# A change to a kernel

A Trainium2 kernel in raw Bass. Each change is traced through the code before it is run; then its result is given, and at the end why.

## The inputs

From the reference program:

~~~python
D_MODEL = 1024
BATCH = 1
SEQ = 512
DEPTH = 2
N_MIXERS = 2
HEAD_DIM = 128
N_MAIN_HEADS = 12
N_MEM_HEADS = 4
N_MEM = 256
INNER = (N_MAIN_HEADS + N_MEM_HEADS) * HEAD_DIM
MAIN_W = N_MAIN_HEADS * HEAD_DIM
MEM_W = N_MEM_HEADS * HEAD_DIM
RET_KEY_DIM = HEAD_DIM // 2
BLOCK_Q = 128
RET_CHUNK = 128
ROPE_BASE = 10000.0
EPS = 1e-6
NEG = -1e30
FOX_IN = 3 * MAIN_W + N_MAIN_HEADS + MEM_W + INNER
RET_IN = 2 * N_MAIN_HEADS * RET_KEY_DIM + MAIN_W + MEM_W + INNER
N_FOX = len(range(0, DEPTH, N_MIXERS))
N_RET = len(range(1, DEPTH, N_MIXERS))
DEPTH_2 = 1
CHUNK = 64
CONV_A_GROUPS = 8
CONV_A_GROUP_DIM = D_MODEL // 16
CONV_A_DIM = CONV_A_GROUPS * CONV_A_GROUP_DIM
CONV_A_WIDTH = 3
DN_HEADS = 4
DN_HEAD_DIM = D_MODEL // 8
DN_DIM = DN_HEADS * DN_HEAD_DIM
DN_CONV_WIDTH = 4
MIX_DIM = CONV_A_DIM + DN_DIM
IN_PROJ_DIM = 3 * CONV_A_DIM + 4 * DN_DIM + 2 * DN_HEADS
N_GROUPS = 4
EXPERTS_PER_GROUP = 8
N_EXPERTS = N_GROUPS * EXPERTS_PER_GROUP
TOP_K = 2
def setup_inputs(seed=0):
    out = dict(first_inputs(seed))
    for name, value in second_inputs(seed + 1).items():
        if name != "x":
            out[name + "_2"] = value
    return out
def setup_inputs(seed=0):
    import zlib
    import numpy as np
    out = dict(_drawn_inputs(seed))
    spreads = {}
    factors = {'mem_norm_g': 6.966}
    for name, (base, spread) in spreads.items():
        noise = np.random.default_rng([zlib.crc32(name.encode()), seed]).standard_normal(out[name].shape)
        drawn = base * np.exp(spread * noise) if base else spread * noise
        out[name] = __import__('jax').numpy.asarray(drawn.astype(out[name].dtype))
    for name, factor in factors.items():
        out[name] = (out[name] * factor).astype(out[name].dtype)
    return out
~~~

## The kernel

This version passes the check below. Parts that the changes do not touch are left out, as marked.

~~~python
import concourse.bass as bass
from concourse import mybir
from contextlib import ExitStack
F32 = mybir.dt.float32
F32R = mybir.dt.float32r
I32 = mybir.dt.int32
ALU = mybir.AluOpType
ACT = mybir.ActivationFunctionType
AX = mybir.AxisListType
P = 128
S = 512
D = 1024
NT = S // P
KD = D // P
# ... lines 15 to 17 left out
MAIN_W, MEM_W = NMAIN * HD, NMEM * HD
INNER = MAIN_W + MEM_W
NEG = -1e30
# ... lines 21 to 25 left out
C_END = C_LVL + NLVL * P
V_DNCONV, V_ACONV, V_ANORM, V_DNNORM, V_END = 0, 48, 60, 64, 65
N_F, N_BA, N_R, N_END = 0, 12, 20, 56
PANEL = 2048
RAW, SPLIT = 2, 3
NG, EPG = 4, 8
NE = NG * EPG
FF = 512
# ... lines 34 to 40 stand in the diff
def panel_order():
    order = []
    for e in range(NE + 1):
# ... lines 44 to 117 left out
def panel_weights(pn, g):
    L, kind = pn["layer"], pn["kind"]
    if kind == "o":
        r0 = MAIN_W + 256 * pn["g"] if pn["g"] < 2 else 256 * (pn["g"] - 2)
# ... lines 122 to 146 left out
def packed_panel(np, pn, g):
    rows = panel_weights(pn, g)
    return np.concatenate([np.concatenate(r, axis=1) if isinstance(r, list) else r for r in rows], axis=1)
def program(nc, A, out):
# ... lines 151 to 202 left out
    with ExitStack() as ctx:
        top = [16512]
        def at(name, shape, dt=F32, offset=None):
            size = 4
            for n in shape[1:]:
                size *= n
            if offset is None:
                offset = top[0]
                top[0] += (size + 31) // 32 * 32
            t = nc.alloc_sbuf_tensor_at(name, shape, dt, offset=offset)
            return t, offset
        cst, _ = at("cst", [P, C_END])
        x, _ = at("x", [P, NT, D])
        gbc, o_gbc = at("gbc", [P, D])
        rope, _ = at("rope", [P, 2, S], offset=o_gbc)
        wn_raw, _ = at("wn_raw", [P, KD, N_END])
        wn_hi, _ = at("wn_hi", [P, KD, N_END], F32R)
        wn_lo, _ = at("wn_lo", [P, KD, N_END], F32R)
        st_, _ = at("stats", [P, 256])
        w_hi, o_w = at("w_hi", [P, SPLIT, PANEL], F32R)
        w_lo, _ = at("w_lo", [P, SPLIT, PANEL], F32R)
        w_raw, _ = at("w_raw", [P, RAW, PANEL])
        hT_hi, o_hT = at("hT_hi", [P, KD, S], F32R)
        hT_lo, _ = at("hT_lo", [P, KD, S], F32R)
        aux, o_aux = at("aux", [P, 2, 2, S])
        gbx, _ = at("gbx", [P, D], offset=o_aux)
        junk, _ = at("junk", [P, D], offset=o_hT + 24576)
        qT, o_q = at("qT", [P, 2, 2, S])
        kT, _ = at("kT", [P, 2, 2, S])
        v, _ = at("v", [P, 2, NT, 256])
        mT_hi, _ = at("mT_hi", [P, KD, NM], F32R, offset=o_q)
        mT_lo, _ = at("mT_lo", [P, KD, NM], F32R, offset=o_q + 4 * KD * NM)
        zs, o_z = at("zs", [P, 2, 2, S])
        kvS, _ = at("kvS", [P, 2 * NMEM * NM], offset=o_z)
        oT_hi, _ = at("oT_hi", [P, 2, 2, S], F32R)
        oT_lo, _ = at("oT_lo", [P, 2, 2, S], F32R)
        kmT, _ = at("kmT", [P, NMEM, NM])
        vm, _ = at("vm", [P, 2, MEM_W])
        sc1, _ = at("sc1", [P, 4 * NM], offset=top[0] - 8192)
        sc1_b, _ = at("sc1_b", [P, NM], offset=top[0] - 4096)
        sc, o_s = at("sc", [P, 2, S])
        pT, _ = at("pT", [P, 2, S])
        og, _ = at("og", [P, S])
        tz, _ = at("tz", [P, S])
        assert top[0] + 2048 <= nc.sbuf_usable_end
        negc, _ = at("negc", [NMAIN, S], offset=top[0])
        xn, _ = at("xn", [P, 2, D], offset=o_s)
        sq, o_sq = at("sq", [P, S], offset=o_s + 4096)
        rt, _ = at("rt", [P, S], offset=top[0])
        gbr = aux[:].rearrange("p a b s -> p (a b) s")
        gq, _ = at("gq", [P, 4, S], offset=o_q)
        gk, _ = at("gk", [P, 4, S], offset=o_q + 8192)
        gv, _ = at("gv", [P, 4, S], offset=o_q + 16384)
        gz, _ = at("gz", [P, 4, S], offset=o_q + 24576)
        ya_hi, _ = at("ya_hi", [P, 4, S], F32R, offset=o_q + 32768)
        ya_lo, _ = at("ya_lo", [P, 4, S], F32R, offset=o_q + 40960)
        o_f = o_q + 49152
        hb, _ = at("hb", [P, 2, S], offset=o_f)
        sg, _ = at("sg", [P, 2, 520], offset=o_f + 4096)
        tz2, _ = at("tz2", [P, S], offset=o_f + 8256)
        sq2, _ = at("sq2", [P, 4, S], offset=o_f + 10304)
        gT, _ = at("gT", [4, S], offset=o_f)
        vn, _ = at("vn", [P, 4, S], offset=o_f)
        kg, _ = at("kg", [P, 4, S], offset=o_f + 8192)
        kd = gv
        dt_, _ = at("dt", [P, S], offset=o_f + 16384)
        dT, _ = at("dT", [P, S], offset=o_f + 18432)
        dt2, _ = at("dt2", [P, S], offset=o_hT + 16384)
        dT2, _ = at("dT2", [P, S], offset=o_hT + 18432)
        dts, dTs = (dt_, dt2), (dT, dT2)
        bt, _ = at("bt", [P, 2, S], offset=o_gbc)
        bt2, _ = at("bt2", [P, 2, S], offset=o_f + 16384)
# ... lines 275 to 280 stand in the diff
        U, _ = at("U", [P, 4, S], offset=o_hT + 16384)
        LT, _ = at("LT", [P, 4, S], offset=o_hT + 24576)
        nw, iT, ob = T_, LT, gk
        SS, _ = at("SS", [P, 2, S], offset=o_hT + 16384)
        vnw, _ = at("vnw", [P, 2, S], offset=o_hT + 16384 + 4096)
        yb_hi, _ = at("yb_hi", [P, 4, S], F32R, offset=o_hT)
        yb_lo, _ = at("yb_lo", [P, 4, S], F32R, offset=o_hT + 8192)
        vecs = st_[:, 140:140 + V_END]
# ... lines 289 to 297 stand in the diff
        mT, _ = at("mT", [P, 2, 256], offset=o_hT + 6144)
# ... lines 299 to 307 stand in the diff
        junk_r, _ = at("junk_r", [P, D], offset=o_s + 8192)
        def xn_t(n, t):
            return xn[:, t % 2, :] if t < 2 or n == 3 else xn_b[:, t - 2, :]
        def tile_bank(n, t, hf):
            return PB[(2 * t + hf) % 4 if n == 3 else 2 + hf]
# ... lines 313 to 322 stand in the diff
            fld[name] = rb[:, c0:c0 + NT * n].rearrange("p (t n) -> p t n", t=NT)
            c0 += NT * n
        def col(n):
            nonlocal c0
            c0 += n
            return rb[:, c0 - n:c0]
        gmx, gpm, m0, m1, gp, de, gsum = [col(4) for _ in range(7)]
        rk, ovk, ek, qk_, blk, tq = [col(8) for _ in range(6)]
        cnt, ovc, ovi, ove = [col(32) for _ in range(4)]
# ... lines 332 to 338 stand in the diff
        nea = gs[:, 192:196]
        ngn = gs[:, 196:212]
        logf = st_[:, 0:48]
# ... lines 342 to 351 left out
        PJ = [ctx.enter_context(nc.psum_tensor(f"PJ{i}", [P, D], F32)) for i in range(2)]
        PB = [ctx.enter_context(nc.psum_tensor(f"PB{i}", [P, S], F32)) for i in range(4)]
        PS, PT, PO = PB[0:2], PB[2], PB[3]
        def sem(name):
            return ctx.enter_context(nc.semaphore(name))
# ... lines 357 to 416 left out
                             "g_tup")]
        g_nmm, g_nw, g_imm, g_iT, g_eg, g_qd, g_vmm, g_vne, g_omm, g_oe, g_smm, g_se = [
            sem(n) for n in ("g_nmm", "g_nw", "g_imm", "g_iT", "g_eg", "g_qd", "g_vmm", "g_vne", "g_omm", "g_oe",
# ... lines 420 to 426 stand in the diff
        (r_mm, r_g, r_e, r_E, r_rk, r_dst, r_ov, r_tab, r_sc, r_ix, r_i2, r_set) = [
            sem(n) for n in ("r_mm", "r_g", "r_e", "r_E", "r_rk", "r_dst", "r_ov", "r_tab", "r_sc",
                             "r_ix", "r_i2", "r_set")]
# ... lines 430 to 438 stand in the diff
        v_ch = sem("v_ch")
        def ret_first(k):
            return k - 4 * units[k]["h"] - units[k]["i"]
# ... lines 442 to 456 left out
        def gain_wait(eng, n):
            eng.wait_ge(s_gain, 16 * n)
# ... lines 459 to 461 left out
        gains_before = [1, 1, 1, 2, 3, 3, 4, 5]
# ... lines 463 to 467 left out
        def _(sp):
            sp.dma_start(xn[:], A["mem"].rearrange("(t p) d -> p t d", p=P)).then_inc(s_mem, 16)
            sp.dma_start(cst[:], A["cst"]).then_inc(s_cst, 16)
            sp.dma_start(x[:], A["x"].rearrange("(t p) d -> p t d", p=P)).then_inc(s_x, 16)
            kv_back = [n for n, pn in enumerate(panels) if pn["layer"] == 1][0]
            for n, pn in enumerate(panels):
                if n == kv_back:
                    sp.wait_ge(v_done, 16)
                    sp.wait_ge(s_kv, 16)
# ... lines 477 to 480 left out
                if n == 1:
                    sp.dma_start(wn_raw[:], A["wn"].rearrange("(k p) n -> p k n", p=P)).then_inc(s_const, 16)
                    sp.dma_start(fb, A["rows"].broadcast_to([P, 20])).then_inc(s_const, 16)
                    sp.dma_start(vecs, A["vecs"]).then_inc(s_const, 16)
                    sp.dma_start(rowc, A["rowc"].broadcast_to([P, R_END])).then_inc(s_const, 16)
                if n >= RAW:
                    sp.wait_ge(hi_done, pieces[n - RAW])
                    sp.wait_ge(lo_done, pieces[n - RAW])
                sp.dma_start(w_raw[:, n % RAW, :], A["w_all"][n]).then_inc(raw_full[n % RAW], 16)
            def load_panel(e, j, n, full):
                one = slice(e, e + 1) if isinstance(e, int) else bass.ds(e, 1)
                sp.dma_start(m_slot(n), A["w_moe"][one, j].rearrange("o p n -> p (o n)")).then_inc(full, 16)
            sp.wait_ge(y_fin, 4)
            sp.wait_ge(mm_done, gdn_step)
            for n, (e, j) in enumerate(PANELS):
                if n == 5:
                    sp.wait_ge(mm_done, o2_first + 8)
                if n == 6:
# ... lines 499 to 504 stand in the diff
            sp.wait_ge(r_ov, 1)
            with sp.register("sp_nov") as r:
                sp.reg_load(r, ov[0:1, NOV:NOV + 1])
                with sp.If(sp.snap(r) > 0):
                    sp.wait_ge(m_mm, len(PANELS))
                    for b in range(NOV):
                        with sp.register(f"sp_e{b}") as re:
                            sp.reg_load(re, ov[0:1, b:b + 1])
                            e = nc.s_assert_within(sp.snap(re), 0, NE - 1)
                            for j in range(6):
                                if b:
                                    sp.wait_ge(m_mm, len(PANELS) + 2 * b - (j < 4))
                                load_panel(e, j, j, m_full[j])
            for t in range(NT):
                sp.wait_ge(s_x1, 5 + t)
                sp.dma_start(out[0, t * P:(t + 1) * P, :], x[:, t, :]).then_inc(s_out, 16)
            sp.wait_ge(s_out, 64)
# ... lines 522 to 526 left out
        def _(pool):
            pool.dma_start(gbc[:], A["gains"][2:3, :].broadcast_to([P, D])).then_inc(s_gain, 16)
            for L in range(2):
                if L == 1:
                    pool.wait_ge(s_read, 56)
                pool.dma_start(gbx[:], A["gains"][L:L + 1, :].broadcast_to([P, D])).then_inc(s_gx, 16)
# ... lines 533 to 536 left out
                else:
                    pool.wait_ge(n_xn, tiles_before[4])
                    pool.dma_start(rope[:], A["rope"].rearrange("a p s -> p a s")).then_inc(s_gain, 16)
# ... lines 540 to 548 left out
            pool.dma_start(gbc[:], A["gains"][6:7, :].broadcast_to([P, D])).then_inc(s_gain, 16)
            pool.wait_ge(s_read, NUNIT)
            pool.dma_start(gbx[:], A["gains"][3:4, :].broadcast_to([P, D])).then_inc(s_gx, 16)
# ... lines 552 to 568 left out
                                       LT[:, c, :].rearrange("p (h n) -> p h n", h=4), m, ALU.mult).then_inc(g_bt, 1)
                    n += 1
# ... lines 571 to 599 stand in the diff
                pool.indirect_dma_start(xs[0:rows, buf, :], None, A["scr_h"],
                                        bass.IndirectOffsetOnAxis(ap=at, axis=0),
                                        bounds_check=S - 1, oob_is_err=False).then_inc(done, 16)
            for p in range(NPAIR):
                if p >= 2:
                    pool.wait_ge(x_tr, p - 1)
                gather(P, p % 2, ix2[:, p:p + 1], x_g[p % 2])
            with pool.register("pool_nov") as r:
                pool.reg_load(r, ov[0:1, NOV:NOV + 1])
                with pool.If(pool.snap(r) > 0):
                    pool.wait_ge(x_tr, NPAIR)
# ... lines 611 to 625 stand in the diff
            def link(ins):
                ch[0] += 1
                ins.then_inc(a_ch, 1)
                act.wait_ge(a_ch, ch[0])
# ... lines 630 to 632 left out
            def split_hi(n, j):
# ... lines 634 to 639 left out
                act.activation(w_hi[:, n % SPLIT, j * w:(j + 1) * w], w_raw[:, n % RAW, j * w:(j + 1) * w],
                               ACT.Copy).then_inc(hi_done, 1)
# ... lines 642 to 661 left out
            def norm_hi(n):
                kind, nt = NORMS[n]
                dst = mT_hi if kind == "mem" else hT_hi
                for q in range(2 * nt):
                    t, hf = q // 2, q % 2
                    act.wait_ge(n_tr, 2 * tiles_before[n] + q + 1)
                    act.activation(dst[:, 4 * hf:4 * hf + 4, t * P:(t + 1) * P],
                                   PB[q % 4][:].rearrange("p (a b) -> p a b", a=4), ACT.Copy).then_inc(n_hi, 1)
            def narrow_out(n, w):
                act.wait_ge(nr_mm, n + 1)
                act.activation(nT[0:w, :], PB[1][0:w, :], ACT.Copy).then_inc(nr_sb, 1)
# ... lines 673 to 677 left out
            def forget_out():
                act.wait_ge(f_cum, 1)
                act.activation(negc[:], PB[1][0:NMAIN, :], ACT.Copy, scale=-1.0).then_inc(f_neg, 1)
            def slot(k, layer):
# ... lines 682 to 686 left out
                if in_layer(k - 1, layer) and units[k - 1]["kind"] != "ret":
# ... lines 688 to 691 left out
                    act.activation(pT[:, (k - 1) % 2, 0:un["w"]], PT[:, 0:un["w"]], ACT.Copy).then_inc(t_copied, 1)
# ... lines 693 to 704 left out
            def evacuate(s):
# ... lines 706 to 710 left out
                if kind in ("cq", "ck", "cv"):
# ... lines 712 to 716 left out
                    act.activation(sg[:, m % 2, 3:3 + S], pj[:, 0:S], ACT.Copy).then_inc(freed_act, 1)
                    return
                if kind == "ah":
                    if st["half"]:
                        act.wait_ge(q_fin, 9 + c)
                    act.activation(hb[:, c, :], pj[:, 0:S], ACT.Copy).then_inc(freed_act, 1)
# ... lines 723 to 810 left out
            def delta_net():
# ... lines 812 to 834 left out
                for c in range(4):
                    act.wait_ge(g_omm, c + 1)
                    act.activation(ob[:, :, c * P:(c + 1) * P], PB[1][:].rearrange("p (h n) -> p h n", h=4),
                                   ACT.Copy).then_inc(g_oe, 1)
# ... lines 839 to 847 left out
            def y_high(h):
                act.wait_ge(y_t, h + 1)
                act.activation(yb_hi[:, h, :], gz[:, h, :], ACT.Copy).then_inc(y_sd, 1)
# ... lines 851 to 864 left out
            def tile_squares(n, t):
# ... lines 866 to 869 left out
                act.activation(sd[:, t:t + 1], ss[:, t:t + 1], ACT.Sqrt, scale=1.0 / D, bias=epst).then_inc(n_sd, 1)
            def tile_hi(n, t):
                dst = hT_hi if n == 3 else rT_hi
                for hf in range(2):
                    act.wait_ge(n_tr, 2 * (tiles_before[n] + t) + hf + 1)
                    act.activation(dst[:, 4 * hf:4 * hf + 4, t * P:(t + 1) * P],
                                   tile_bank(n, t, hf)[:].rearrange("p (a b) -> p a b", a=4),
                                   ACT.Copy).then_inc(n_hi, 1)
# ... lines 878 to 884 left out
            for s, st in enumerate(steps):
                L = st["layer"]
                if s == 0 or steps[s - 1]["layer"] != L:
# ... lines 888 to 893 left out
                    if L == 0:
                        act.wait_ge(s_const, 64)
                        act.activation(wn_hi[:], wn_raw[:], ACT.Copy).then_inc(s_wn, 1)
# ... lines 897 to 927 left out
            def router_logits_out(t):
                ts = slice(t * P, (t + 1) * P)
                act.wait_ge(nr_mm, 3 + t)
                act.activation(nT[0:36, ts], (PB[1], PJ[0])[t % 2][0:36, ts], ACT.Copy).then_inc(nr_sb, 1)
# ... lines 932 to 934 left out
            act.activation(fld["ge"], fld["gs"], ACT.Exp).then_inc(r_e, 1)
            act.wait_ge(r_g, 2)
            act.activation(de, de, ACT.Exp).then_inc(r_e, 1)
            def x_copy_act(buf):
                return act.activation(xT[:, buf, 0:4, :].rearrange("p a b -> p (a b)"), PB[0][:], ACT.Copy)
            def tanh_half(i):
                return act.activation(th[:, i, :], PJ[0][:, S * i:S * i + 256], ACT.Tanh, scale=0.5)
# ... lines 942 to 953 stand in the diff
                if e:
                    act.wait_ge(h_tr, e)
                    mT_copy((e - 1) % 2).then_inc(h_cp, 1)
                if e < NE:
                    act.wait_ge(m_mm, PANEL_NO[e, 3] + 1)
                    if e >= 2:
                        act.wait_ge(h_mid, e - 1)
                    tanh_half(e % 2).then_inc(h_th, 1)
                if e % 2 == 0 and e // 2 + 1 < NPAIR:
                    p = e // 2 + 1
                    act.wait_ge(x_tr, p + 1)
                    x_copy_act(p % 2).then_inc(x_ca, 1)
# ... lines 966 to 975 stand in the diff
                    with act.Fori(0, NOV) as b:
                        act.wait_ge(x_tr, b + (NPAIR + 1))
                        x_copy_act(0).then_inc(x_ca, 1)
                        act.wait_ge(m_mm, b * 2 + (len(PANELS) + 1))
                        tanh_half(0).then_inc(h_th, 1)
# ... lines 981 to 992 stand in the diff
        @block.vector
        def _(dve):
            ch = [0]
            def link(ins):
                ch[0] += 1
                ins.then_inc(v_ch, 1)
                dve.wait_ge(v_ch, ch[0])
            def split_lo(n, j):
# ... lines 1001 to 1003 left out
                dve.tensor_tensor(w_lo[:, n % SPLIT, j * w:(j + 1) * w], w_raw[:, n % RAW, j * w:(j + 1) * w],
                                  w_hi[:, n % SPLIT, j * w:(j + 1) * w].bitcast(F32),
                                  ALU.subtract).then_inc(lo_done, 1)
            def norm_scale(n):
                kind, nt = NORMS[n]
                src = xn if kind == "mem" else x
                if n % 2 and kind == "x":
                    gain = gbx
                    dve.wait_ge(s_gx, 16 * gains_before[n])
                else:
                    gain = gbc
                    gain_wait(dve, gains_before[n])
# ... lines 1016 to 1027 left out
                for t in range(nt):
                    root(t)
                    if n == 6 and t >= 2:
                        dve.wait_ge(hn_st[t % 2], 16 * (t // 2))
# ... lines 1032 to 1040 left out
            def norm_lo(n, t):
                kind, nt = NORMS[n]
                hi, lo = (mT_hi, mT_lo) if kind == "mem" else (hT_hi, hT_lo)
                for hf in range(2):
                    q = 2 * t + hf
                    dve.wait_ge(n_hi, 2 * tiles_before[n] + q + 1)
                    dve.tensor_tensor(lo[:, 4 * hf:4 * hf + 4, t * P:(t + 1) * P],
                                      PB[q % 4][:].rearrange("p (a b) -> p a b", a=4),
                                      hi[:, 4 * hf:4 * hf + 4, t * P:(t + 1) * P].bitcast(F32),
                                      ALU.subtract).then_inc(n_lo, 1)
            def forget_in():
                dve.wait_ge(f_mm, 1)
                dve.tensor_tensor(logf.rearrange("p (t h) -> p t h", t=NT),
                                  PB[0][:, 0:48].rearrange("p (t h) -> p t h", t=NT),
                                  fb[:, 0:NMAIN].unsqueeze(1).broadcast_to([P, NT, NMAIN]),
                                  ALU.add).then_inc(f_in, 1)
            def forget_log():
                dve.wait_ge(f_ln, 1)
                dve.scalar_tensor_tensor(logf, logf, 0.0, absf, ALU.min, ALU.subtract).then_inc(f_log, 1)
# ... lines 1060 to 1082 left out
            def decay(k):
# ... lines 1084 to 1094 left out
            def gate(k):
                un = units[k]
                L, g, h = un["layer"], un["g"], un["h"]
                par = g % 2
# ... lines 1099 to 1106 left out
            def split_head(un):
                L, g, h = un["layer"], un["g"], un["h"]
                par = g % 2
# ... lines 1110 to 1312 left out
            def y_low(h):
                dve.wait_ge(y_sd, Y_HIGH[h])
                dve.tensor_tensor(yb_lo[:, h, :], gz[:, h, :], yb_hi[:, h, :].bitcast(F32),
                                  ALU.subtract).then_inc(y_fin, 1)
# ... lines 1317 to 1344 left out
            def tile_lo(n, t):
                hi, lo = (hT_hi, hT_lo) if n == 3 else (rT_hi, rT_lo)
                for hf in range(2):
                    dve.wait_ge(n_hi, 2 * (tiles_before[n] + t) + hf + 1)
                    dve.tensor_tensor(lo[:, 4 * hf:4 * hf + 4, t * P:(t + 1) * P],
                                      tile_bank(n, t, hf)[:].rearrange("p (a b) -> p a b", a=4),
                                      hi[:, 4 * hf:4 * hf + 4, t * P:(t + 1) * P].bitcast(F32),
                                      ALU.subtract).then_inc(n_lo, 1)
# ... lines 1353 to 1362 left out
            for s, st in enumerate(steps):
                L = st["layer"]
                if s == 0 or steps[s - 1]["layer"] != L:
# ... lines 1366 to 1370 left out
                    if L == 0:
                        dve.wait_ge(s_wn, 1)
                        dve.tensor_tensor(wn_lo[:], wn_raw[:], wn_hi[:].bitcast(F32), ALU.subtract).then_inc(s_wn, 1)
# ... lines 1374 to 1430 left out
            dve.tensor_tensor(F["gs"], Lg, wide(gmx, NG), ALU.subtract).then_inc(r_g, 1)
# ... lines 1432 to 1441 left out
            dve.tensor_tensor(de, m1, m0, ALU.subtract).then_inc(r_g, 1)
            for i in range(2):
                Ei = F[f"E{i}"]
                for g in range(NG):
                    tt(Ei[:, :, EPG * g:EPG * (g + 1)], F[f"oh{i}"],
                       F["goh"][:, :, g:g + 1].broadcast_to([P, NT, EPG]), ALU.mult)
# ... lines 1448 to 1453 stand in the diff
            tt(gates[:, 0:4], gp, gsum, ALU.mult)
            tt(gates[:, 4:8], gates[:, 0:4], de, ALU.mult)
            for i in range(2):
                tt(F["tm"], F[f"E{i}"], rowc[:, R_I32:R_I32 + NE].unsqueeze(1).broadcast_to([P, NT, NE]), ALU.mult)
# ... lines 1458 to 1474 left out
            tt(blk, ovk, qk_, ALU.add)
            link(dve.scalar_tensor_tensor(blk, blk, float(NE - 1), ek, ALU.add, ALU.subtract))
            link(dve.tensor_scalar(tq, qk_, 1.0, None, ALU.min))
# ... lines 1478 to 1486 stand in the diff
            link(dve.tensor_reduce(cx[:, 0:NOV], c7, AX.X, ALU.add))
            link(dve.tensor_scalar(cx[:, 0:NOV], cx[:, 0:NOV], float(NE - 1), None, ALU.min))
            link(dve.tensor_copy(cx[:, NOV:NOV + 1], ovi[:, NE - 1:NE]))
            dve.tensor_copy(ov[:], cx).then_inc(r_ov, 1)
            def x_copy_dve(buf):
                return dve.tensor_copy(xT[:, buf, 4:8, :].rearrange("p a b -> p (a b)"), PB[1][:])
# ... lines 1493 to 1547 stand in the diff
                kind, nt = NORMS[n]
                for q in range(2 * nt):
                    t, hf = q // 2, q % 2
# ... lines 1551 to 1576 left out
            def products(s, middle):
# ... lines 1578 to 1623 left out
                elif kind == "o":
                    wh, wl = w_view(n, 2)
                    par = st["g"] % 2
# ... lines 1627 to 1635 left out
            def scores(k):
                un = units[k]
                par, h, i, w, b = un["g"] % 2, un["h"], un["i"], un["w"], k % 2
# ... lines 1639 to 1676 left out
            def values(k):
                un = units[k]
                par, h, i, w = un["g"] % 2, un["h"], un["i"], un["w"]
# ... lines 1680 to 1920 left out
            def down_panel(j, n, i):
                w = m_slot(n)
                for kk in range(2):
                    for c in range(2):
                        last = pe.matmul(PJ[1][c * CAP:(c + 1) * CAP, S * i:S * i + S],
                                         mT[:, i, kk * P + j * CAP:kk * P + (j + 1) * CAP],
# ... lines 1927 to 1932 stand in the diff
                pe.wait_ge(x_g[p % 2], 16 * (p // 2 + 1))
# ... lines 1934 to 1939 stand in the diff
            for e in range(NE + 1):
                if e < NE:
                    if e % 2 == 0:
                        pe.wait_ge(x_ca, e // 2 + 1)
                        pe.wait_ge(x_cd, e // 2 + 1)
                    if e >= 2:
                        pe.wait_ge(h_mid, e - 1)
                for j in range(4):
                    if j == 2 and e:
                        pe.wait_ge(h_mid, e)
                        if e >= 3:
                            pe.wait_ge(h_cp, e - 2)
                        hidden_transpose((e - 1) % 2).then_inc(h_tr, 1)
                    if e < NE:
# ... lines 1954 to 1976 stand in the diff
                        pe.wait_ge(h_mid, b + NE)
                        for j in range(4):
                            pe.wait_ge(m_full[j], b * 16 + 16 * (SLOT_USES[j] + 1))
                            last = gate_up_panel(j, j, 0, 0, 0)
                        last.then_inc(m_mm, 1)
                        pe.wait_ge(h_mid, b + (NE + 1))
# ... lines 1983 to 1993 stand in the diff
    perm = np.zeros((P, P), f)
    for b in (0, 64):
# ... lines 1996 to 1998 left out
    parts = [np.eye(P), np.ones((P, P)), i <= j, i < j, np.where(j <= i, 0, NEG), np.where(i <= j, 0, NEG),
# ... lines 2000 to 2003 left out
    cst = np.concatenate([np.asarray(p, f) for p in parts], axis=1)
    inv = (1.0 / (f(10000.0) ** (np.arange(32, dtype=f) / f(32)))).astype(f)
    ang = (np.arange(S, dtype=f)[None, :] * inv[:, None]).astype(f)
    rope = np.stack([np.tile(np.cos(ang), (4, 1)), np.tile(np.sin(ang), (4, 1))]).astype(f)
    lg = np.log1p(-np.exp2(-5.0 - np.arange(NMAIN)))
    dist = np.arange(S)[None, None, :] - np.arange(P)[:, None, None]
    decay = np.where(dist >= 0, np.exp(lg[None, :, None] * np.maximum(dist, 0)), 0).astype(f)
    return cst, rope, decay
def kernel(**inputs):
# ... lines 2013 to 2021 left out
    cst, rope, decay = constants(np)
    arrays = {
# ... lines 2024 to 2029 left out
        "wn": np.concatenate([g["fox_w_in"][0][:, 3 * MAIN_W:3 * MAIN_W + NMAIN], g["w_in_2"][0][:, 3584:3592],
                              g["router_group_w_2"][0], g["router_expert_w_2"][0]], axis=1),
# ... lines 2032 to 2038 stand in the diff
    arrays = {k: np.ascontiguousarray(a) for k, a in arrays.items()}
    nc = bacc.Bacc("TRN2", target_bir_lowering=False, num_devices=1)
# ... lines 2041 to 2049 stand in the diff
    program(nc, A, out)
    r = run_bass_kernel_spmd(nc, [{"in_" + k: a for k, a in arrays.items()}], core_ids=[0])
    return r.results[0]["out_0"]
~~~

## The check

Each version is built for the chip and then run in the instruction-level simulator with its race detector on. The run must end, and the outputs must be finite and agree with the reference within bounds. A version can fail by a data race, a semaphore race, a deadlock, NaN or inf, wrong values, a read of memory that it has not written, or a refusal by the build. The simulator fills memory that was never written with NaN and refuses most reads of bytes that still belong to an earlier tile.

## Change 1, to the kernel above

~~~diff
--- before.py
+++ after.py
@@ -34,7 +34,7 @@
 CAP = 64
 NOV = (2 * S - 1) // CAP
 NB = NE + NOV + 1
-NSLOT = 14
+NSLOT = 17
 Y_ROOT, Y_HIGH = (1, 2, 4, 6), (3, 5, 7, 8)
 ROUND, HALF = float(3 << 22), (CAP - 1) / 2
 NPAIR = NE // 2
@@ -275,6 +275,7 @@
         def bt_(n):
             return (bt, bt2)[n % 4 // 2][:, n % 2, :]
         gs, _ = at("gs", [P, 512], offset=top[0])
+        toks, _ = at("toks", [P, S], offset=top[0])
         nT, _ = at("nT", [36, S], offset=top[0])
         T_, _ = at("T", [P, 4, S], offset=o_hT)
         TT, _ = at("TT", [P, 4, S], offset=o_hT + 8192)
@@ -289,9 +290,13 @@
         rowc = st_[:, 205:205 + R_END]
         m_a, _ = at("m_a", [P, 6, PANEL], offset=o_aux)
         m_b, _ = at("m_b", [P, 8, PANEL], offset=o_w)
+        m_c, _ = at("m_c", [P, 2, PANEL], offset=o_hT + 16384)
+        m_d, _ = at("m_d", [P, PANEL], offset=o_f)
         o_m = o_aux + 4 * 6 * PANEL
         xs, _ = at("xs", [P, 2, D], offset=o_m)
-        ys, _ = at("ys", [P, 2, S], offset=o_m + 8192)
+        yh, _ = at("yh", [P, 2, S], F32R, offset=o_s)
+        yl, _ = at("yl", [P, 2, S], F32R, offset=o_s + 4096)
+        G, _ = at("G", [P, 2, S], F32R, offset=o_s + 8192)
         th, _ = at("th", [P, 2, 256], offset=o_hT)
         sg_, _ = at("msl", [P, 2, 256], offset=o_hT + 2048)
         mid, _ = at("mid", [P, 2, 256], offset=o_hT + 4096)
@@ -299,9 +304,10 @@
         xT, _ = at("xT", [P, 2, KD, P], offset=o_hT + 8192)
         def m_slot(n):
             s = n % NSLOT
-            return m_a[:, s, :] if s < 6 else m_b[:, s - 6, :]
-        yg, _ = at("yg", [P, 2 * NT, D], offset=o_aux)
-        rb, _ = at("rb", [P, 2048], offset=o_hT + 18432)
+            if s < 14:
+                return m_a[:, s, :] if s < 6 else m_b[:, s - 6, :]
+            return m_c[:, s - 14, :] if s < 16 else m_d[:]
+        rb, _ = at("rb", [P, 2048], offset=o_hT)
         rT_hi, _ = at("rT_hi", [P, KD, S], F32R, offset=o_hT + 16384)
         rT_lo, _ = at("rT_lo", [P, KD, S], F32R, offset=o_w + 49152)
         xn_b, _ = at("xn_b", [P, 2, D], offset=o_f)
@@ -313,10 +319,16 @@
         oi = 16512 + 4 * C_END + 4 * NT * D + 4 * D
         ti, _ = at("ti", [P, NT], I32, offset=oi)
         di, _ = at("di", [P, 8], I32, offset=oi + 32)
-        yi, _ = at("yi", [P, 8], I32, offset=oi + 64)
-        ix, _ = at("ix", [P, NB], I32, offset=oi + 96)
-        ov, _ = at("ov", [P, NOV + 1], I32, offset=oi + 96 + 4 * NB)
-        ix2, _ = at("ix2", [P, NPAIR], I32, offset=oi + 96 + 4 * NB + 4 * (NOV + 1))
+        ix, _ = at("ix", [P, NB, 2], I32, offset=oi + 64)
+        ixb, _ = at("ixb", [P, NB, 2], offset=oi + 64)
+        ov, _ = at("ov", [P, NOV + 1], I32, offset=oi + 64 + 8 * NB)
+        ix2, _ = at("ix2", [P, NPAIR], I32, offset=oi + 64 + 8 * NB + 4 * (NOV + 1))
+        o_tg = oi + 64 + 8 * NB + 4 * (NOV + 1) + 4 * NPAIR
+        tg, _ = at("tg", [P, 8, 2], I32, offset=o_tg)
+        tgb, _ = at("tgb", [P, 8, 2], offset=o_tg)
+        ixf, _ = at("ixf", [P, NB], offset=o_tg + 64)
+        hg, _ = at("hg", [P, NB], offset=o_tg + 64 + 4 * NB)
+        assert o_tg + 64 + 8 * NB <= oi + 4 * KD * N_END
         fld, c0 = {}, 0
         for name, n in (("L", 36), ("gs", 4), ("ge", 4), ("gw", 4), ("goh", 4), ("t4", 32), ("sel", 8), ("w8", 8),
                         ("oh0", 8), ("oh1", 8), ("E0", 32), ("E1", 32), ("E", 32), ("tm", 32)):
@@ -332,7 +344,7 @@
         cmp7 = col(NOV * NE)
         cx = col(NOV + 1)
         assert c0 <= 2048
-        gates = gs[:, 224:232]
+        gates = tgb[:, :, 1]
         ba = gs[:, 0:32].rearrange("p (c n) -> p c n", c=4)
         bexp, aexp, aabs = gs[:, 32:48], gs[:, 48:64], gs[:, 64:80]
         beta, lg, gn, egn, gl, edk, egl = [gs[:, 80 + 16 * n:96 + 16 * n] for n in range(7)]
@@ -420,7 +432,7 @@
                              "g_smm", "g_se")]
         y_sq, y_ms, y_sd, y_fin = [sem(n) for n in ("y_sq", "y_ms", "y_sd", "y_fin")]
         nr_mm, nr_sb = sem("nr_mm"), sem("nr_sb")
-        y_zero = sem("y_zero")
+        s_tok = sem("s_tok")
         y_t = sem("y_t")
         m_full = [sem(f"m_full{i}") for i in range(NSLOT)]
         hn_st = [sem("hn_st0"), sem("hn_st1")]
@@ -430,9 +442,7 @@
         m_mm, x_tr, x_ca, x_cd = [sem(n) for n in ("m_mm", "x_tr", "x_ca", "x_cd")]
         x_g = [sem("x_g0"), sem("x_g1")]
         h_th, h_sl, h_mid, h_tr, h_cp, y_ev = [sem(n) for n in ("h_th", "h_sl", "h_mid", "h_tr", "h_cp", "y_ev")]
-        y_st = [sem("y_st0"), sem("y_st1")]
-        c_g = [sem(f"c_g{i}") for i in range(2 * NT)]
-        c_x = sem("c_x")
+        y_lo, h_G, c_mm, c_add = [sem(n) for n in ("y_lo", "h_G", "c_mm", "c_add")]
         s_out = sem("s_out")
         s_x1 = sem("s_x1")
         a_ch = sem("a_ch")
@@ -499,6 +509,10 @@
                     sp.wait_ge(mm_done, NSTEP)
                 if n == 12:
                     sp.wait_ge(r_mm, 1)
+                    sp.dma_start(toks[:], A["toks"].broadcast_to([P, S])).then_inc(s_tok, 16)
+                if n == 16:
+                    for par in range(2):
+                        sp.wait_ge(hn_st[par], 16 * NT // 2)
                 if n >= NSLOT:
                     sp.wait_ge(m_mm, n - NSLOT + 1)
                 load_panel(e, j, n, m_full[n % NSLOT])
@@ -571,29 +585,26 @@
             pool.wait_ge(g_umm, 4 * NLVL)
             pool.dma_start(gbc[:], A["gains"][4:5, :].broadcast_to([P, D])).then_inc(s_gain, 16)
             pool.iota(ti[:], [[P, NT]], base=0, channel_multiplier=1).then_inc(r_set, 1)
-            pool.memset(ix[:], S).then_inc(r_set, 1)
-            pool.wait_ge(r_set, 2)
-            pool.dma_start(A["scr_tab"].rearrange("(p b) o -> p (b o)", p=CAP), ix[0:CAP, :]).then_inc(r_tab, 16)
+            pool.memset(ix[:, :, 0], S).then_inc(r_set, 1)
+            pool.memset(ix[:, :, 1], 0).then_inc(r_set, 1)
+            pool.wait_ge(r_set, 3)
+            pool.dma_start(A["scr_tab"].rearrange("(p b) o -> p b o", p=CAP), ix[0:CAP, :, :]).then_inc(r_tab, 16)
             for t in range(NT):
                 pool.wait_ge(n_xn, tiles_before[6] + t + 1)
                 pool.dma_start(A["scr_h"][t * P:(t + 1) * P, :], xn_t(6, t)).then_inc(hn_st[t % 2], 16)
             pool.memset(xs[:], 0.0).then_inc(r_set, 1)
-            pool.wait_ge(r_set, 3)
-            for r0 in range(NE * CAP, (NE + NOV) * CAP, P):
-                r1 = min(r0 + P, (NE + NOV) * CAP)
-                pool.dma_start(A["scr_y"][r0:r1, :], xs[0:r1 - r0, 0, :]).then_inc(y_zero, 16)
+            pool.wait_ge(r_set, 4)
             pool.dma_start(gbc[:], A["gains"][5:6, :].broadcast_to([P, D])).then_inc(s_gain, 16)
             pool.wait_ge(r_tab, 16)
             pool.wait_ge(r_dst, 1)
             for n in range(8):
                 pool.indirect_dma_start(A["scr_tab"], bass.IndirectOffsetOnAxis(ap=di[:, n:n + 1], axis=0),
-                                        ti[:, n % 4:n % 4 + 1], None).then_inc(r_sc, 16)
+                                        tg[:, n, :], None).then_inc(r_sc, 16)
             pool.wait_ge(r_sc, 128)
             for par in range(2):
-                pool.dma_start(ix[par * CAP:par * CAP + CAP, :],
-                               A["scr_tab"].rearrange("(p b) o -> p (b o)", p=CAP)).then_inc(r_ix, 16)
+                pool.dma_start(ix[par * CAP:par * CAP + CAP, :, :],
+                               A["scr_tab"].rearrange("(p b) o -> p b o", p=CAP)).then_inc(r_ix, 16)
             pool.wait_ge(r_i2, 2)
-            pool.wait_ge(y_zero, 16 * -(-NOV * CAP // P))
             pool.wait_ge(hn_st[0], 16 * NT // 2)
             pool.wait_ge(hn_st[1], 16 * NT // 2)
             def gather(rows, buf, at, done):
@@ -611,15 +622,7 @@
                     for b in range(NOV):
                         if b:
                             pool.wait_ge(x_tr, NPAIR + b)
-                        gather(CAP, 0, ix[0:CAP, NE + b:NE + b + 1], x_g[0])
-                    pool.wait_ge(y_st[0], 32 * (NPAIR + NOV))
-            for i in range(2):
-                pool.wait_ge(y_st[i], 32 * NPAIR)
-            for n in range(2 * NT):
-                i = n % 2 * NT + n // 2
-                pool.indirect_dma_start(yg[:, n, :], None, A["scr_y"],
-                                        bass.IndirectOffsetOnAxis(ap=yi[:, i:i + 1], axis=0),
-                                        bounds_check=(NE + NOV) * CAP - 1, oob_is_err=False).then_inc(c_g[n], 16)
+                        gather(CAP, 0, ix[0:CAP, NE + b, 0:1], x_g[0])
         @block.scalar
         def _(act):
             ch = [0]
@@ -942,12 +945,7 @@
             def mT_copy(i):
                 return act.activation(mT[:, i, :], PB[2 + i][:, 0:256], ACT.Copy)
             def y_copy(i):
-                return act.activation(ys[:, i, :], PJ[1][:, S * i:S * i + S], ACT.Copy)
-            def y_store(blk, i, done):
-                rows = slice(blk * CAP, blk * CAP + CAP) if isinstance(blk, int) else bass.ds(blk * CAP, CAP)
-                for h in range(2):
-                    act.dma_start(A["scr_y"][rows, h * S:(h + 1) * S],
-                                  ys[h * CAP:(h + 1) * CAP, i, :]).then_inc(done, 16)
+                return act.activation(yh[:, i, :], PJ[1][:, S * i:S * i + S], ACT.Copy)
             act.wait_ge(x_tr, 1)
             x_copy_act(0).then_inc(x_ca, 1)
             for e in range(NE + 1):
@@ -966,10 +964,8 @@
                 if e:
                     act.wait_ge(m_mm, PANEL_NO[e - 1, 5] + 1)
                     if e >= 3:
-                        act.wait_ge(y_st[(e - 1) % 2], 32 * ((e - 1) // 2))
+                        act.wait_ge(c_mm, 4 * ((e - 1) // 2))
                     y_copy((e - 1) % 2).then_inc(y_ev, 1)
-                    act.wait_ge(y_ev, e)
-                    y_store(e - 1, (e - 1) % 2, y_st[(e - 1) % 2])
             with act.register("act_nov") as r:
                 act.reg_load(r, ov[0:1, NOV:NOV + 1])
                 with act.If(act.snap(r) > 0):
@@ -981,12 +977,11 @@
                         act.wait_ge(h_tr, b + (NE + 1))
                         mT_copy(0).then_inc(h_cp, 1)
                         act.wait_ge(m_mm, b * 2 + (len(PANELS) + 2))
-                        act.wait_ge(y_st[0], b * 32 + 32 * NPAIR)
+                        act.wait_ge(c_mm, b * 4 + 4 * NPAIR)
                         y_copy(0).then_inc(y_ev, 1)
-                        act.wait_ge(y_ev, b + (NE + 1))
-                        y_store(b + NE, 0, y_st[0])
+                    act.wait_ge(c_add, 8 * (NPAIR + NOV))
             for t in range(NT):
-                act.wait_ge(c_x, 2 * t + 2)
+                act.wait_ge(c_add, 8 * (NPAIR - 1) + 2 * t + 2)
                 link(act.activation(PJ[t % 2][:], x[:, t, :], ACT.Square, accum_out=ss[:, t:t + 1]))
                 act.activation(sd[:, t:t + 1], ss[:, t:t + 1], ACT.Sqrt, scale=1.0 / D,
                                bias=epst).then_inc(n_sd, 1)
@@ -1448,6 +1443,9 @@
             dve.tensor_tensor(F["E"], F["E0"], F["E1"], ALU.add).then_inc(r_E, 1)
             red(gsum, F["ge"], ALU.add)
             link(dve.reciprocal(gp, gsum))
+            dve.wait_ge(r_set, 1)
+            for i in range(2):
+                link(dve.tensor_copy(tg[:, 4 * i:4 * i + 4, 0], ti[:]))
             dve.wait_ge(r_e, 2)
             link(dve.tensor_scalar(gsum, de, 1.0, None, ALU.add))
             link(dve.reciprocal(gsum, gsum))
@@ -1478,9 +1476,7 @@
             tt(blk, blk, tq, ALU.mult)
             tt(blk, blk, ek, ALU.add)
             link(dve.scalar_tensor_tensor(tq, rk, float(NB), blk, ALU.mult, ALU.add))
-            link(dve.tensor_copy(di[:], tq))
-            link(dve.scalar_tensor_tensor(tq, blk, float(CAP), rk, ALU.mult, ALU.add))
-            dve.tensor_copy(yi[:], tq).then_inc(r_dst, 1)
+            dve.tensor_copy(di[:], tq).then_inc(r_dst, 1)
             c7 = cmp7.rearrange("p (j e) -> p j e", j=NOV)
             tt(c7, ovi.unsqueeze(1).broadcast_to([P, NOV, NE]),
                rowc[:, R_J:R_J + NOV].unsqueeze(2).broadcast_to([P, NOV, NE]), ALU.is_le)
@@ -1493,55 +1489,85 @@
             def hidden_silu(i):
                 return dve.scalar_tensor_tensor(sg_[:, i, :], th[:, i, :], 1.0, PJ[0][:, S * i:S * i + 256],
                                                 ALU.add, ALU.mult)
-            def hidden_mid(i):
-                return dve.scalar_tensor_tensor(mid[:, i, :], sg_[:, i, :], 0.5, PJ[0][:, S * i + 256:S * i + S],
-                                                ALU.mult, ALU.mult)
+            def hidden_mid(i, b):
+                return dve.scalar_tensor_tensor(mid[:, i, :], sg_[:, i, :], hg[:, b:b + 1],
+                                                PJ[0][:, S * i + 256:S * i + S], ALU.mult, ALU.mult)
+            def slot_rows(i, b):
+                dve.tensor_scalar(G[:, i, :], toks[:], ixf[:, b:b + 1], None, ALU.is_equal).then_inc(h_G, 1)
+            def y_low(i):
+                dve.tensor_tensor(yl[:, i, :], PJ[1][:, S * i:S * i + S], yh[:, i, :].bitcast(F32),
+                                  ALU.subtract).then_inc(y_lo, 1)
+            def add_tile(n, t, banks):
+                dve.wait_ge(c_mm, 4 * n + t + 1)
+                if n:
+                    dve.wait_ge(c_add, 8 * n - 8 + 2 * t + 2)
+                for c in range(2):
+                    xc = x[:, t, c * S:(c + 1) * S]
+                    dve.tensor_tensor(xc, xc, banks[c][:], ALU.add).then_inc(c_add, 1)
+            def last_banks(t):
+                return PB[0:2] if t % 2 == 0 else PB[2:4]
             dve.wait_ge(r_ix, 32)
             for par in range(2):
                 rows = slice(par * CAP, par * CAP + CAP)
-                dve.tensor_copy(ix2[rows, :], ix[rows, par:NE:2]).then_inc(r_i2, 1)
+                dve.tensor_copy(ix2[rows, :], ix[rows, par:NE:2, 0]).then_inc(r_i2, 1)
+            link(dve.tensor_copy(ixf[:], ix[:, :, 0]))
+            link(dve.tensor_scalar(hg[:], ixb[:, :, 1], 0.5, None, ALU.mult))
+            dve.wait_ge(s_tok, 16)
+            slot_rows(0, 0)
+            slot_rows(1, 1)
             dve.wait_ge(x_tr, 1)
             x_copy_dve(0).then_inc(x_cd, 1)
-            for e in range(NE):
+            for e in range(NE + 1):
+                if e % 2 and e >= 3:
+                    p = (e - 3) // 2
+                    for t in range(NT):
+                        add_tile(p, t, PB[0:2])
+                    dve.wait_ge(c_mm, 4 * (p + 1))
+                    slot_rows(0, 2 * p + 2)
+                    slot_rows(1, 2 * p + 3)
+                if e == NE:
+                    dve.wait_ge(y_ev, NE)
+                    y_low((NE - 1) % 2)
+                    break
                 dve.wait_ge(h_th, e + 1)
                 hidden_silu(e % 2).then_inc(h_sl, 1)
                 dve.wait_ge(h_sl, e + 1)
                 if e >= 2:
                     dve.wait_ge(h_tr, e - 1)
-                hidden_mid(e % 2).then_inc(h_mid, 1)
+                hidden_mid(e % 2, e).then_inc(h_mid, 1)
                 if e % 2 == 0 and e // 2 + 1 < NPAIR:
                     p = e // 2 + 1
                     dve.wait_ge(x_tr, p + 1)
                     x_copy_dve(p % 2).then_inc(x_cd, 1)
+                if e:
+                    dve.wait_ge(y_ev, e)
+                    y_low((e - 1) % 2)
+            gain_wait(dve, gains_before[7])
+            for t in range(NT):
+                add_tile(NPAIR - 1, t, last_banks(t))
             with dve.register("dve_nov") as r:
                 dve.reg_load(r, ov[0:1, NOV:NOV + 1])
                 with dve.If(dve.snap(r) > 0):
-                    with dve.Fori(0, NOV) as b:
-                        dve.wait_ge(x_tr, b + (NPAIR + 1))
+                    for b in range(NOV):
+                        dve.wait_ge(x_tr, NPAIR + 1 + b)
                         x_copy_dve(0).then_inc(x_cd, 1)
-                        dve.wait_ge(h_th, b + (NE + 1))
+                        dve.wait_ge(c_mm, 4 * (NPAIR + b))
+                        slot_rows(0, NE + b)
+                        dve.wait_ge(h_th, NE + 1 + b)
                         hidden_silu(0).then_inc(h_sl, 1)
-                        dve.wait_ge(h_sl, b + (NE + 1))
-                        hidden_mid(0).then_inc(h_mid, 1)
-            def combine(t):
-                for n in (2 * t, 2 * t + 1):
-                    i = n % 2 * NT + t
-                    dve.wait_ge(c_g[n], 16)
-                    if n % 2:
-                        dve.wait_ge(c_x, n)
-                    dve.scalar_tensor_tensor(x[:, t, :], yg[:, n, :], gates[:, i:i + 1], x[:, t, :],
-                                             ALU.mult, ALU.add).then_inc(c_x, 1)
+                        dve.wait_ge(h_sl, NE + 1 + b)
+                        hidden_mid(0, NE + b).then_inc(h_mid, 1)
+                        dve.wait_ge(y_ev, NE + 1 + b)
+                        y_low(0)
+                        for t in range(NT):
+                            add_tile(NPAIR + b, t, PB[0:2])
             def last_norm(t):
                 dve.wait_ge(n_sd, sums_before[7] + t + 1)
                 link(dve.reciprocal(rstd[:, t:t + 1], sd[:, t:t + 1]))
                 dve.scalar_tensor_tensor(x[:, t, :], x[:, t, :], rstd[:, t:t + 1], gbc[:],
                                          ALU.mult, ALU.mult).then_inc(s_x1, 1)
-            gain_wait(dve, gains_before[7])
             for t in range(NT):
-                combine(t)
-                if t:
-                    last_norm(t - 1)
-            last_norm(NT - 1)
+                last_norm(t)
         @block.tensor
         def _(pe):
             def norm_transpose(n):
@@ -1927,6 +1953,28 @@
                                          w[:, kk * D + c * S:kk * D + (c + 1) * S],
                                          start=(j == 0 and kk == 0), stop=(j == 1 and kk == 1))
                 return last
+            def combine(n, t, banks, experts):
+                parts = [(i, y) for i in experts for y in (yh, yl)]
+                for m, (i, y) in enumerate(parts):
+                    for c in range(2):
+                        rows = slice(c * CAP, (c + 1) * CAP)
+                        last = pe.matmul(banks[c][:], G[rows, i, t * P:(t + 1) * P], y[rows, i, :],
+                                         start=(m == 0), stop=(m == len(parts) - 1))
+                last.then_inc(c_mm, 1)
+            def pair_combine(p, t):
+                if t == 0:
+                    pe.wait_ge(y_lo, 2 * p + 2)
+                    pe.wait_ge(h_G, 2 * p + 2)
+                if p == NPAIR - 1:
+                    pe.wait_ge(c_add, 8 * p + 2 * max(t - 1, 0))
+                    combine(p, t, PB[0:2] if t % 2 == 0 else PB[2:4], (0, 1))
+                    return
+                if t == 0:
+                    pe.wait_ge(x_ca, min(p + 3, NPAIR))
+                    pe.wait_ge(x_cd, min(p + 3, NPAIR))
+                else:
+                    pe.wait_ge(c_add, 8 * p + 2 * t)
+                combine(p, t, PB[0:2], (0, 1))
             def panel_ready(n):
                 pe.wait_ge(m_full[n % NSLOT], 16 * (n // NSLOT + 1))
             def transpose_next(p):
@@ -1934,6 +1982,8 @@
                 if p:
                     pe.wait_ge(x_ca, p)
                     pe.wait_ge(x_cd, p)
+                if p >= 3:
+                    pe.wait_ge(c_add, 8 * (p - 2))
                 pair_transpose(p % 2).then_inc(x_tr, 1)
             pe.wait_ge(r_dst, 1)
             transpose_next(0)
@@ -1954,23 +2004,27 @@
                         n = PANEL_NO[e, j]
                         panel_ready(n)
                         gate_up_panel(j, n, e % 2, e // 2 % 2, e % 2).then_inc(m_mm, 1)
+                    if e % 2 and e >= 3:
+                        pair_combine((e - 3) // 2, j)
                 if e % 2 == 0 and e // 2 + 1 < NPAIR:
                     transpose_next(e // 2 + 1)
                 if e:
                     pe.wait_ge(h_cp, e)
                     if e >= 3:
                         pe.wait_ge(y_ev, e - 2)
+                        pe.wait_ge(y_lo, e - 2)
                     for j in range(2):
                         n = PANEL_NO[e - 1, 4 + j]
                         panel_ready(n)
                         down_panel(j, n, (e - 1) % 2).then_inc(m_mm, 1)
+            for t in range(NT):
+                pair_combine(NPAIR - 1, t)
             with pe.register("pe_nov") as r:
                 pe.reg_load(r, ov[0:1, NOV:NOV + 1])
                 with pe.If(pe.snap(r) > 0):
                     with pe.Fori(0, NOV) as b:
                         pe.wait_ge(x_g[0], b * 16 + (8 * NPAIR + 16))
-                        pe.wait_ge(x_ca, b + NPAIR)
-                        pe.wait_ge(x_cd, b + NPAIR)
+                        pe.wait_ge(c_add, b * 8 + 8 * NPAIR)
                         pair_transpose(0).then_inc(x_tr, 1)
                         pe.wait_ge(x_ca, b + (NPAIR + 1))
                         pe.wait_ge(x_cd, b + (NPAIR + 1))
@@ -1983,11 +2037,16 @@
                         pe.wait_ge(h_cp, b + NE)
                         hidden_transpose(0).then_inc(h_tr, 1)
                         pe.wait_ge(h_cp, b + (NE + 1))
-                        pe.wait_ge(y_ev, b + NE)
+                        pe.wait_ge(y_lo, b + NE)
                         for j in range(2):
                             pe.wait_ge(m_full[4 + j], b * 16 + 16 * (SLOT_USES[4 + j] + 1))
                             last = down_panel(j, 4 + j, 0)
                         last.then_inc(m_mm, 1)
+                        pe.wait_ge(y_lo, b + (NE + 1))
+                        pe.wait_ge(h_G, b + (NE + 1))
+                        for t in range(NT):
+                            pe.wait_ge(c_add, b * 8 + (8 * NPAIR + 2 * t))
+                            combine(NPAIR, t, PB[0:2], (0,))
 def constants(np):
     f = np.float32
     i, j = np.arange(P)[:, None], np.arange(P)[None, :]
@@ -2032,7 +2091,7 @@
         "rows": np.concatenate([g["fox_b_f"], g["dn_a_log_2"], g["dn_dt_bias_2"]], axis=1),
         "vecs": np.concatenate([vec("dn_conv_w_2", 12), vec("conv_a_w_2", 4), vec("conv_a_norm_g_2", 4),
                                 vec("dn_norm_g_2", 1)], axis=1),
-        "cst": cst, "rope": rope, "decay": decay,
+        "cst": cst, "rope": rope, "decay": decay, "toks": np.arange(S, dtype=np.float32)[None],
         "rowc": np.concatenate([np.arange(NG, 0, -1), np.arange(EPG, 0, -1), np.arange(NE),
                                 ]).astype(np.float32)[None],
     }
@@ -2041,9 +2100,8 @@
     A = {k: nc.dram_tensor("in_" + k, a.shape, mybir.dt.from_np(a.dtype), kind="ExternalInput").ap()
          for k, a in arrays.items()}
     out = nc.dram_tensor("out_0", (1, S, D), F32, kind="ExternalOutput").ap()
-    A["scr_tab"] = nc.dram_tensor("scr_tab", (CAP * NB, 1), I32).ap()
+    A["scr_tab"] = nc.dram_tensor("scr_tab", (CAP * NB, 2), I32).ap()
     A["scr_h"] = nc.dram_tensor("scr_h", (S, D), F32).ap()
-    A["scr_y"] = nc.dram_tensor("scr_y", ((NE + NOV) * CAP, D), F32).ap()
     A["scr_g"] = nc.dram_tensor("scr_g", (4, S), F32).ap()
     A["scr_kv"] = nc.dram_tensor("scr_kv", (P, 2 * NMEM * NM), F32).ap()
     A["scr_c"] = nc.dram_tensor("scr_c", (NMAIN, S), F32).ap()
~~~

### Trace

1. The hunks in order.
 - `NSLOT` goes from 14 to 17.
 - `toks` is placed at `top[0]`, over `gs` and `nT`.
 - `m_c` is at `o_hT + 16384` and `m_d` at `o_f`. `ys` goes. `yh`, `yl` and `G` are placed from `o_s`.
 - `m_slot` is extended, `yg` goes, and `rb` moves to `o_hT`.
 - `ix` becomes pairs. `yi` goes; `tg`, `ixf` and `hg` arrive. `gates` is a view of `tgb`.
 - Semaphores: `y_zero`, `y_st`, `c_g` and `c_x` go; `s_tok`, `y_lo`, `h_G`, `c_mm` and `c_add` arrive.
 - SP loads `toks` at n=12 and waits for `hn_st` at n=16.
 - Pool scatters (token, gate) rows and drops the zero stores and final gathers.
 - ACT writes `yh`; its waits move to `c_mm` and `c_add`.
 - DVE fills `tg`, `ixf`, `hg`, `G` and `yl`, and adds PSUM into `x`.
 - PE gains `combine` on PB[0:2], and on PB[2:4] for the last pair.
 - Host: `toks` is added, `scr_tab` is two wide, `scr_y` goes.

2. Space from `o_q = o_aux+8192`. qT, kT, v and zs take 32768, oT_hi and oT_lo 16384, giving `o_f = o_q+49152`. kmT and vm take 8192, so `o_s = o_f+8192`. `m_d` is 8192 bytes and ends at `o_s`. `xs` starts at `o_aux+49152 = o_q+40960` and ends at `o_f`. `yh`, `yl` and `G` take 12288 bytes, exactly sc, pT, og and tz, ending at `top[0]`. `m_c` takes 16384 bytes and ends at `o_aux`. No live overlap among these.

3. Index area. NOV = 1023//64 = 15 and NB = 48. `ix` takes 384 bytes from oi+64, `ov` 64, `ix2` 64, so `o_tg = oi+576`. The end is oi+576+64+384 = oi+1024, under 1792. The assertion holds.

4. Does a new panel overwrite live data? `m_c` (n=14, 15) covers `rT_hi`, and `m_d` (n=16) covers `xn_b`. SP has passed `sp.wait_ge(r_mm, 1)` at n=12, and at n=16 waits for 32 on both `hn_st`, the two stores each. The line incrementing `r_mm` is left out; the older slots 12 and 13 sit on `rT_lo` behind this same wait, so it stands for the router matmuls. `toks` over `nT` rests on it too, with `gates` moved away from `gs`.

5. `rb` at `o_hT` now covers `th`, `msl`, `mid` and `mT`. Could ACT write `th` while DVE still reads `rb`? `tanh_half(0)` waits for `m_mm` of panel (0,3). PE reaches that after `pe.wait_ge(x_cd, 1)`, and the increment of `x_cd` sits behind the whole routing computation in the DVE's queue, including `ov`. The Trainium skill's PSUM page calls this queue strict FIFO. Pool reads only the integer tables. Closed.

6. Table contents. `dve.wait_ge(r_set, 1)` is met by the iota, first of the `r_set` increments on Pool. `tg[:, 4*i:4*i+4, 0]` gets `ti`, so tg[p,n,0] = (n%4)*128+p, as the old scatter sent. The gates go to word 1 through the float view before `r_dst`. `ix` is preset to (512, 0) and stored after `r_set` 3; `xs` waits for 4. Counts agree. `ixb` word 1 is a gate or 0.0, and both partition halves are reloaded (`r_ix` 32) before `ixf` and `hg` are read. Rows of empty slots have token 512, matching nothing in 0..511, and gate 0.

7. Arithmetic. `hidden_mid` uses `hg[:, b:b+1]`, which is 0.5 times the gate for slot p%64. `down_panel` leaves model half c on partitions c*64 upward. `combine` contracts `G[rows,...]` (64 by 128) with `y[rows, i, :]` (64 by 512) into `banks[c]`: both operands start at partition 0 or 64, and the output is one bank. Each bank gets start at m=0 and stop at the last m; the two row halves go to different banks. The result row is token t*128+p, matching `x[:, t, :]`. The F32R operands are written as F32R by ACT or DVE.

8. First trips. PE e=2 transposes pair 2 and issues down for expert 1. DVE e=2 ends with `y_ev` 2 and `y_low(1)`, giving `y_lo`=2. PE e=3, j=0: pair 0 waits for `y_lo` 2, `h_G` 2, and `x_ca`, `x_cd` 3, all reachable. Tiles 1 to 3 wait for `c_add` 2, 4, 6. DVE e=3 waits for `c_mm` 1..4 before its silu. PE at j=2 needs `h_mid` 3, done in DVE e=2. No cycle. Then `slot_rows` rewrites G after `c_mm` 4, taking `h_G` to 4.

9. Reuse of `yh`. ACT e=3 writes yh[0] after `c_mm` 4, e=4 writes yh[1] after 4, e=5 writes yh[0] after 8; pair 1 is combined at PE e=5 before the down panels. At e=32 the wait is 60, that is pairs 0..14. `yl` is rewritten after the matching `y_ev`. PE overwrites PJ[1] only after both `y_ev` and `y_lo` e-2.

10. PB[0:2] shared by transposes and combines. Transpose 3 at PE e=4 waits for `c_add` 8; pair 1 at e=5 waits for `x_ca` 4. The last transpose, 15, is at e=28 with `c_add` 104; pair 13 at e=29 waits for 16 copies. Pair 14 at e=31 has no transpose between, and its t=0 branch has no `c_add` wait. Can it overwrite pair 13's last tile while DVE reads it? It waits for `h_G` 30, incremented by `slot_rows(1, 29)`, which follows all of pair 13's adds in the DVE queue, and for `y_lo` 30, later still. That page's FIFO statement, plus an increment at completion, orders it. Closed.

11. Last pair. `c_add` waits are 120, 120, 122, 124; tile 2 reuses PB[0:2] after tile 0's two adds, tile 3 PB[2:4] after tile 1's. PB[2:4] were free after `h_cp` 32. DVE waits for `c_mm` 61..64. ACT's Square waits for 122 + 2t, so tile t is complete, and its PJ targets were last read by earlier DVE instructions.

12. Overflow branch, b=0. Transposing waits for `c_add` 128. `h_G` and `y_lo` reach 33, as awaited. ACT waits for `c_mm` 64, and the adds for 65..68. At b=14 the total is 8*31 = 248, ACT's exit wait. Pool and DVE wait for matching `x_tr` values. `SLOT_USES` is left out, so its value cannot be tested.

13. Names. A second `y_low` is defined in the DVE block, after the steps loop has run, so earlier calls used the old one. `x` has a same-engine read after write between pairs; `dve.wait_ge(c_add, 8 * n - 8 + 2 * t + 2)` covers both halves. PSUM is one input of each add, the other is SBUF: legal. Semaphores fall by 12 and rise by 5+3.

14. No fault was found. The riskiest access is pair 14's first write to PB[0:2], closed by `pe.wait_ge(h_G, 2 * p + 2)` and DVE order. What remains open is the unseen lines for `r_mm` and `SLOT_USES`. The forecast is a pass.

Verdict before the run: it passes the check (chance of passing: 82 in 100).

### Result

The version read memory that it had not written, or went out of bounds.

~~~text
RuntimeError: Attempt to read data for sbuf tensor tg_140 (id: 97) accessed memory that's potentially conflicting with
  - tgb_141 (line 212, 
~~~

## Trying a fix

The message names a read through `tg` and, as conflicting, `tgb`, whose entry carries line 212; the text is cut there. Change 1 places `tg` and `tgb` separately at `o_tg`. `ti` goes to word 0 through `tg`, while `gates = tgb[:, :, 1]` puts the gates in word 1 through `tgb`. Pool then scatters `tg[:, n, :]`, both words, so the simulator finds word 1 belonging to another tensor. Trace step 6 followed the values and took the float view for granted. Both types have to be accesses of one tensor, as `w_hi[...].bitcast(F32)` already is; another wait would leave the ownership unchanged. The same slip stands at `ixb`: the DMAs fill `ix`, and `hg` is computed from `ixb[:, :, 1]`. Both extra placements have to go.

~~~diff
--- before.py
+++ after.py
@@ -321,10 +321,8 @@
         di, _ = at("di", [P, 8], I32, offset=oi + 32)
         ix, _ = at("ix", [P, NB, 2], I32, offset=oi + 64)
-        ixb, _ = at("ixb", [P, NB, 2], offset=oi + 64)
         ov, _ = at("ov", [P, NOV + 1], I32, offset=oi + 64 + 8 * NB)
         ix2, _ = at("ix2", [P, NPAIR], I32, offset=oi + 64 + 8 * NB + 4 * (NOV + 1))
         o_tg = oi + 64 + 8 * NB + 4 * (NOV + 1) + 4 * NPAIR
         tg, _ = at("tg", [P, 8, 2], I32, offset=o_tg)
-        tgb, _ = at("tgb", [P, 8, 2], offset=o_tg)
         ixf, _ = at("ixf", [P, NB], offset=o_tg + 64)
         hg, _ = at("hg", [P, NB], offset=o_tg + 64 + 4 * NB)
@@ -345,5 +343,5 @@
         cx = col(NOV + 1)
         assert c0 <= 2048
-        gates = tgb[:, :, 1]
+        gates = tg[:].bitcast(F32)[:, :, 1]
         ba = gs[:, 0:32].rearrange("p (c n) -> p c n", c=4)
         bexp, aexp, aabs = gs[:, 32:48], gs[:, 48:64], gs[:, 64:80]
@@ -1512,5 +1510,5 @@
                 dve.tensor_copy(ix2[rows, :], ix[rows, par:NE:2, 0]).then_inc(r_i2, 1)
             link(dve.tensor_copy(ixf[:], ix[:, :, 0]))
-            link(dve.tensor_scalar(hg[:], ixb[:, :, 1], 0.5, None, ALU.mult))
+            link(dve.tensor_scalar(hg[:], ix[:].bitcast(F32)[:, :, 1], 0.5, None, ALU.mult))
             dve.wait_ge(s_tok, 16)
             slot_rows(0, 0)
~~~

Gate bits are now written and scattered through `tg`, and loaded and read through `ix`, so neither access crosses tensors. Offsets, byte counts and waits stay the same. The new risk is small: slicing after a same-size bitcast. The larger risk is a fault further on that the early stop hid, in the shared banks, the left-out `r_mm` and `SLOT_USES` lines, or the overflow branch. The printed waits there hold on recount, so a pass is likelier than not. Chance of passing: 77 in 100.

The patched version passed the check.

The run confirms that one owner for each table satisfies the simulator's check; the patched version was not run on a chip. Addresses, values, waits and instructions are the same as before, so the patch only quiets the check, and no data error was there to cure. It gives up no overlap and no part of the change. The `ix` hunk was not tested alone, so its need is not proven.

## Why change 1 failed

The rule comes from the check's text: most reads are refused where their bytes still belong to another tensor, even at the same address and with the intended bits in place. Before the change the scatter read `ti` and the gates stayed in `gs`, so no read spanned two owners.

The gate writes precede the `r_dst` increment in DVE's queue, strict FIFO by the Trainium skill's PSUM page, with completed `link` waits between, and Pool waits for `r_dst`. By the code this fault is checker only; the failing version was not run on a chip.

The trace in hindsight. Step 6 went wrong: "The gates go to word 1 through the float view before `r_dst`." It checked order and values, and took `tgb` for a view. The printed line `tgb, _ = at("tgb", [P, 8, 2], offset=o_tg)` calls `at`, which calls `alloc_sbuf_tensor_at`: a new tensor. Real views in the same code use `.bitcast(F32)`.

The same step passed `ixb`. The value it gives for word 1, "a gate or 0.0", is right for the bytes, but the step did not ask under which name they were written: no printed line writes through `ixb`. Step 3 added up this very area and looked only at its size.

Step 14's forecast of a pass falls with it, and the access that failed was not the one it called the riskiest; what it says of how pair 14's write is ordered holds. The sizes of step 3, the first trips of step 8 and the balance of 12 against 8 semaphores in step 13 hold. The run of the patched version showed no second fault.

To carry over. When a change stores two dtypes in one small table, check whether the second name is a `bitcast` of the first or another allocation at the same offset, and for every read list the name under which each of its bytes was last written.
